# A change to a kernel

A Trainium2 kernel in raw Bass for eight cores. Each change is traced through the code before it is run; then its result is given, and at the end why.

## The inputs

From the reference program:

~~~python
D_MODEL = 1024
BATCH = 8
SEQ = 2048
DEPTH = 2
N_MIXERS = 2
EXPAND = 2
BRANCH_WIDTH = EXPAND * D_MODEL
HG_HEAD_DIM = 128
HG_HEADS = BRANCH_WIDTH // HG_HEAD_DIM
HG_CHUNK = 16
SW_HEAD_DIM = 64
SW_Q_HEADS = BRANCH_WIDTH // SW_HEAD_DIM
SW_KV_HEADS = SW_Q_HEADS // 8
SW_GROUP = SW_Q_HEADS // SW_KV_HEADS
SW_Q_WIDTH = SW_Q_HEADS * SW_HEAD_DIM
SW_KV_WIDTH = SW_KV_HEADS * SW_HEAD_DIM
SW_WINDOW = 128
SW_BLOCK = 128
SW_SCALE = SW_HEAD_DIM ** -0.5
N_A = (DEPTH + 1) // 2
N_B = DEPTH // 2
DEEPNORM_ALPHA = (2.0 * DEPTH) ** 0.25
DEEPNORM_BETA = (8.0 * DEPTH) ** -0.25
LN_EPS = 1e-5
RMS_EPS = 1e-6
ADA_INIT = 0.2
def setup_inputs(seed: int = 0) -> dict:
    key = jax.random.key(seed)
    ks = jax.random.split(key, 13)
    f32 = jnp.float32
    def nrm(k, shape, s):
        return s * jax.random.normal(k, shape, f32)
    sw_in_width = SW_Q_WIDTH + 2 * SW_KV_WIDTH + BRANCH_WIDTH
    return {
        'x': nrm(ks[0], (BATCH, SEQ, D_MODEL), 1.0),
        'c': nrm(ks[1], (BATCH, D_MODEL), 1.0),
        'ada_w': nrm(ks[2], (DEPTH, D_MODEL, 3 * D_MODEL), ADA_INIT * D_MODEL ** -0.5),
        'ada_b': nrm(ks[3], (DEPTH, 3 * D_MODEL), 0.02),
        'ln_g': 1.0 + nrm(ks[4], (DEPTH, D_MODEL), 0.02),
        'ln_b': nrm(ks[5], (DEPTH, D_MODEL), 0.02),
        'hg_w_in': nrm(ks[6], (N_A, D_MODEL, 4 * BRANCH_WIDTH), D_MODEL ** -0.5),
        'hg_w_out': nrm(ks[7], (N_A, BRANCH_WIDTH, D_MODEL), DEEPNORM_BETA * BRANCH_WIDTH ** -0.5),
        'hg_lb_logits': nrm(ks[8], (N_A + 1, BRANCH_WIDTH), 1.0),
        'hg_norm_w': 1.0 + nrm(ks[9], (N_A, HG_HEAD_DIM), 0.02),
        'sw_w_in': nrm(ks[10], (N_B, D_MODEL, sw_in_width), D_MODEL ** -0.5),
        'sw_w_out': nrm(ks[11], (N_B, SW_Q_WIDTH, D_MODEL), DEEPNORM_BETA * SW_Q_WIDTH ** -0.5),
        'sw_sinks': nrm(ks[12], (N_B, SW_Q_HEADS), 0.5),
    }
~~~

## The kernel

This version passes the check below. Parts that the changes do not touch are left out, as marked.

~~~python
import numpy as np
from contextlib import ExitStack
import concourse.bass as bass
import concourse.mybir as mybir
from concourse.bass_utils import run_bass_kernel_spmd
F32 = mybir.dt.float32
BF16 = mybir.dt.bfloat16
AF = mybir.ActivationFunctionType
ALU = mybir.AluOpType
T = 2048
D = 1024
ALPHA = (2.0 * 2) ** 0.25
SLOPES = [float(2.0 ** (-8.0 * (i + 1) / 32)) for i in range(32)]
BIG = 1.0e6
OCTETS = [[(2 * G + par) * 8 + 4 * ih + i for par in range(2) for i in range(4)] for G in range(2) for ih in range(2)]
def build_program():
    nc = bass.Bass("TRN2", target_bir_lowering=False)
    pe, act, dve, pool, sp = nc.tensor, nc.scalar, nc.vector, nc.gpsimd, nc.sync
    def din(name, shape):
        return nc.dram_tensor(name, list(shape), F32, kind="ExternalInput").ap()
    x_d = din("x", [T, D])
    xT_d = din("xT", [4, 128, 8 * 512])
# ... lines 23 to 36 left out
    ident_d = din("ident", [128, 128])
    tri_d = din("tri", [128, 128])
    smask_d = din("smask", [128, 512])
    dist_d = din("dist", [128, 256])
    out_d = nc.dram_tensor("out", [T, D], F32, kind="ExternalOutput").ap()
    with ExitStack() as st:
        def sb(name, shape, dt=F32):
            return st.enter_context(nc.sbuf_tensor("sb_" + name, list(shape), dt))
        def sem(name):
            return st.enter_context(nc.semaphore(name))
        pair01 = st.enter_context(nc.psum_tensor("pair01", [128, 1024], F32))
        pair23 = st.enter_context(nc.psum_tensor("pair23", [128, 1024], F32))
        banks = [pair01[:, 0:512], pair01[:, 512:1024], pair23[:, 0:512], pair23[:, 512:1024]]
        banks += [st.enter_context(nc.psum_tensor(f"bank{i}", [128, 512], F32))[:, :] for i in range(4, 8)]
        ident_f = sb("ident_f", [128, 128])
        ident_b = sb("ident_b", [128, 128], BF16)
        tri_b = sb("tri_b", [128, 128], BF16)
# ... lines 54 to 77 left out
        def f32v(kb, n):
            return arena[:, kb * 256: kb * 256 + n]
        def bf16v(kb, n):
            return arena[:, kb * 256: kb * 256 + n // 2].bitcast(BF16)
# ... lines 82 to 98 left out
        Nst = f32v(89, 1024).rearrange("p (c n) -> p c n", n=128)
        Mst = [bf16v(93 + i, 512).rearrange("p (c n) -> p c n", n=128) for i in range(2)]
        oTf = oT[:, :, :].rearrange("p e t -> p (e t)")
        ada0 = [oTf[:, i * 4096:(i + 1) * 4096].rearrange("p (c n) -> p c n", n=512) for i in range(4)]
        ada1 = [oTf[:, (4 + i) * 4096:(5 + i) * 4096].rearrange("p (c n) -> p c n", n=512) for i in range(4)]
        xTs = [oTf[:, (4 + 2 * i) * 4096:(6 + 2 * i) * 4096].bitcast(F32).rearrange("p (c n) -> p c n", n=512) for i in range(2)]
        xTs += [f32v(61, 4096).rearrange("p (c n) -> p c n", n=512), xTs[0]]
        wo0 = [bf16v(k, 2048).rearrange("p (c n) -> p c n", n=1024) for k in (16, 0, 4, 8, 28, 20, 24, 12)]
        wo1 = [bf16v(k, 4096).rearrange("p (c n) -> p c n", n=1024) for k in (53, 61, 69, 37)]
        xin = [[f32v(k, 1024) for k in (44, 48, 77, 89)], [f32v(k, 1024) for k in (81, 0, 4, 8)]]
        tC = [f32v(40, 1024), f32v(32, 1024)]
        lnp_g = [f32v(81, 1024), f32v(12, 1024)]
        lnp_b = [f32v(85, 1024), f32v(20, 1024)]
        wkv = bf16v(53, 4096).rearrange("p (c n) -> p c n", n=512)
        wq1 = [bf16v(k, 4096).rearrange("p (c n) -> p c n", n=512) for k in (61, 0)]
        wz1 = [bf16v(k, 4096).rearrange("p (c n) -> p c n", n=512) for k in (69, 8)]
        kT = bf16v(20, 4096).rearrange("p (g t) -> p g t", t=T)
        v1 = bf16v(28, 4160).rearrange("p (t g d) -> p t g d", g=4, d=65)
        P = [bf16v(45 + 4 * i, 2048) for i in range(2)]
        szo = [f32v(16 + 2 * i, 512) for i in range(2)]
        otm = [bf16v(93 + i, 512) for i in range(2)]
        Mk = [bf16v(81 + 4 * i, 2048).rearrange("p (b h t) -> p b h t", b=2, h=8) for i in range(2)]
        qTo = [bf16v(k, 2048).rearrange("p (i t) -> p i t", t=512) for k in (77, 89)]
        ld_cst, ld_id, ld_tri, ld_gate, ld_dist = (
            sem("ld_cst"), sem("ld_id"), sem("ld_tri"), sem("ld_gate"), sem("ld_dist"))
        ld_ada0, ld_ada1 = [sem(f"ld_ada0{i}") for i in range(4)], [sem(f"ld_ada1{i}") for i in range(4)]
        ld_xT = [sem(f"ld_xT{i}") for i in range(4)]
        ld_sm, ld_idf = sem("ld_sm"), sem("ld_idf")
        ld_FZ, ld_QV = [sem("ld_FZa"), sem("ld_FZb")], [sem("ld_QVa"), sem("ld_QVb")]
        ld_wo0, ld_wo1 = [sem(f"ld_wo0{j}") for j in range(8)], [sem(f"ld_wo1{j}") for j in range(4)]
        ld_kv, ld_q1, ld_z1 = sem("ld_kv"), [sem("ld_q1a"), sem("ld_q1b")], [sem("ld_z1a"), sem("ld_z1b")]
        ld_x = [sem(f"ld_x{i}") for i in range(4)]
        ld_ln = sem("ld_ln")
        st_x1, st_out = [sem(f"st_x1{i}") for i in range(4)], [sem(f"st_out{i}") for i in range(4)]
# ... lines 133 to 135 left out
        h0a_ok, h0d_ok = sem("h0a_ok"), sem("h0d_ok")
        f_ps, z_ps, q_ps, v_ps = sem("f_ps"), sem("z_ps"), sem("q_ps"), sem("v_ps")
        tr_ps, sc_ps, up_ps, o_ps, n_ps = sem("tr_ps"), sem("sc_ps"), sem("up_ps"), sem("o_ps"), sem("n_ps")
        th_ok, kp_ok, tz_ok, g_ok, am_ok = sem("th_ok"), sem("kp_ok"), sem("tz_ok"), sem("g_ok"), sem("am_ok")
        E2_ok, E1_ok, sq_ok, rl_ok, rs_ok = sem("E2_ok"), sem("E1_ok"), sem("sq_ok"), sem("rl_ok"), sem("rs_ok")
        v_ok = sem("v_ok")
        b_ok, qt_ok, kTt_ok, pm_ok = sem("b_ok"), sem("qt_ok"), sem("kTt_ok"), sem("pm_ok")
        S_ok, u_ok, sz_ok = sem("S_ok"), sem("u_ok"), sem("sz_ok")
# ... lines 144 to 150 left out
        M_ok, p_exp, t1_ok, q1_ok = sem("M_ok"), sem("p_exp"), sem("t1_ok"), sem("q1_ok")
        pm1_ok, sz1_ok, dn_ok, rd_ok, on1_ok, oT1_ok = (
            sem("pm1_ok"), sem("sz1_ok"), sem("dn_ok"), sem("rd_ok"), sem("on1_ok"), sem("oT1_ok"))
        wd_ok = sem("wd_ok")
        def s_step(V, b):
            return 2 * V + b - (V // 16 + 1)
        def no_prev(V):
            return V % 16 == 0
        def q_no(o, tb, i):
            return (o * 4 + tb) * 4 + i
        def pool_gd(U):
            b3 = bb[U % 2].rearrange("p (c t) -> p c t", t=128)
            g3 = gg[U % 4].rearrange("p (c t) -> p c t", t=128)
            if not 0 <= U < 64:
                return
            pool.wait_ge(b_ok, U + 1)
            pool.tensor_tensor(g3, b3, b3[:, :, 63:64].to_broadcast([128, 4, 128]), ALU.subtract).then_inc(gd_ok, 1)
        def pool_kt(U):
            if not 0 <= U < 64:
                return
            pool.wait_ge(E2_ok, U + 1)
            if U >= 4:
                pool.wait_ge(sc_ps, U - 3)
            pool.tensor_tensor(kt[U % 4], kp[U % 4], E2, ALU.mult).then_inc(kt_ok, 1)
# ... lines 175 to 184 left out
        def pool_M(U):
# ... lines 186 to 194 left out
            pool.tensor_tensor(Mst[U % 2][:, lo:4, :], Nst[:, s0 + lo:s0 + 4, :],
                               aa[U % 2][:, lo:4, 0:1].to_broadcast([128, 4 - lo, 128]), ALU.mult).then_inc(M_st, 1)
        def pool_oT(U):
            if not 0 <= U < 64:
# ... lines 199 to 202 left out
            if h >= 8 and h % 2 == 0 and i == 0:
                pool.wait_ge(ada_ps, 5 + (h - 8) // 2)
            pool.tensor_tensor(oT[:, h, i * 512:(i + 1) * 512], uu[U % 4], rs[U % 4], ALU.mult).then_inc(oT_ok, 1)
        def pool_w_FZ(h):
            if h > 15:
                return
            if h >= 2:
                pool.wait_ge(f_ps, 4 * h - 4)
                pool.wait_ge(z_ps, 4 * h - 4)
            pool.dma_start(out=wFZ[h % 2], in_=hgfz_d[h].rearrange("p (a c n) -> p a c n", a=2, n=128)).then_inc(ld_FZ[h % 2], 16)
        def pool_w_QV(h):
            if not 0 <= h <= 15:
                return
            if h >= 2:
                pool.wait_ge(q_ps, 4 * h - 4)
                pool.wait_ge(v_ps, 4 * h - 4)
            pool.dma_start(out=wQV[h % 2], in_=hgqv_d[h].rearrange("p (a c n) -> p a c n", a=2, n=128)).then_inc(ld_QV[h % 2], 16)
        def pool_w_ada(slot, landed, n):
            pool.dma_start(out=slot, in_=adaw_d[n].rearrange("p (c n) -> p c n", n=512)).then_inc(landed, 16)
        late_ada = [4, 5, 6, 7, 8, 9, 10, 11]
        def pool_wo0(j):
            pool.dma_start(out=wo0[j], in_=hgwo_d[j // 2][:, (j % 2) * 2048:(j % 2) * 2048 + 2048].rearrange("p (c n) -> p c n", n=1024)).then_inc(ld_wo0[j], 16)
        def pool_wo1(j):
            pool.dma_start(out=wo1[j], in_=swwo_d[j].rearrange("p (c n) -> p c n", n=1024)).then_inc(ld_wo1[j], 16)
        def pool_w_sw(view, s, n):
            pool.dma_start(out=view, in_=swwi_d[n].rearrange("p (c n) -> p c n", n=512)).then_inc(s, 16)
        def pool_period(h):
# ... lines 230 to 235 left out
            if h == 0:
                pool.wait_ge(h0a_ok, 16)
                pool.wait_ge(h0d_ok, 16)
            if 4 <= h < 8:
                pool.wait_ge(ada_ps, h - 3)
# ... lines 241 to 282 left out
        def pool_norm(L):
            for tt in range(16):
# ... lines 285 to 287 left out
                if tt == 0:
                    pool.wait_ge(ld_ln, 32 * (L + 1))
                pool.tensor_tensor(xa, xa, lnp_g[L], ALU.mult).then_inc(lg_ok, 1)
                pool.wait_ge(lg_ok, i + 1)
                pool.tensor_tensor(xa, xa, lnp_b[L], ALU.add).then_inc(y_ok, 1)
                if L == 0 and tt == 2:
                    pool_w_sw(wkv, ld_kv, 4)
                if L == 0 and tt == 5:
                    pool_w_sw(wq1[0], ld_q1[0], 0)
                if L == 0 and tt == 8:
                    pool_w_sw(wz1[0], ld_z1[0], 5)
        def pool_w(V):
            pool.wait_ge(sz1_ok, V + 1)
            pool.wait_ge(rd_ok, V + 1)
            s3 = szo[V % 2].rearrange("p (h d) -> p h d", d=64)
            pool.tensor_tensor(s3, s3, den[V % 2][:, :].unsqueeze(2).to_broadcast([128, 8, 64]), ALU.mult).then_inc(wd_ok, 1)
        def pool_mixer1():
            for V in range(64):
                pool_w(V)
                if V == 1:
                    pool.wait_ge(c_ps, 32)
                    pool_w_sw(wq1[1], ld_q1[1], 1)
                if V == 2:
                    pool_w_sw(wz1[1], ld_z1[1], 6)
                if V == 5:
                    pool.wait_ge(kv_ps, 16)
                    pool_wo1(0)
                if V == 20:
                    pool_wo1(3)
                if V == 12:
                    pool.wait_ge(q1_ps, q_no(0, 3, 3) + 1)
                    pool_w_sw(wq1[0], ld_q1[0], 2)
                if V == 16:
                    pool.wait_ge(z1_ps, 16)
                    pool_w_sw(wz1[0], ld_z1[0], 7)
                if V == 28:
                    pool.wait_ge(q1_ps, q_no(1, 3, 3) + 1)
                    pool_w_sw(wq1[1], ld_q1[1], 3)
                if V == 32:
                    pool.wait_ge(z1_ps, 32)
                    pool_w_sw(wz1[1], ld_z1[1], 8)
                if V == 44:
                    pool.wait_ge(q1_ps, q_no(2, 3, 3) + 1)
                    pool_wo1(1)
                if V == 48:
                    pool.wait_ge(z1_ps, 48)
                    pool_wo1(2)
        def pool_program():
            pool_w_ada(ada0[0], ld_ada0[0], 0)
            pool_w_ada(ada0[1], ld_ada0[1], 1)
            pool_w_FZ(0)
            pool_w_ada(ada0[2], ld_ada0[2], 2)
            pool_w_ada(ada0[3], ld_ada0[3], 3)
            pool.dma_start(out=ident_b[:], in_=ident_d).then_inc(ld_id, 16)
            pool.dma_start(out=tri_b[:], in_=tri_d).then_inc(ld_tri, 16)
            pool.wait_ge(ld_xT[1], 16)
            pool_w_QV(0)
            pool.wait_ge(ld_xT[2], 16)
            pool_w_FZ(1)
            pool.dma_start(out=distm[:], in_=dist_d).then_inc(ld_dist, 16)
            pool_gd(0)
            pool_kt(0)
            pool_kh(0)
            pool_gd(1)
            pool_kt(1)
            pool_M(0)
            for h in range(17):
                pool_period(h)
            pool.wait_ge(n_ps, 64)
            pool.wait_ge(oT_ok, 64)
            pool_norm(0)
            pool_mixer1()
            pool_norm(1)
        def sp_program():
            sp.dma_start(out=cT[:], in_=cT_d).then_inc(ld_cst, 16)
            sp.dma_start(out=adabT[:], in_=adabT_d.rearrange("p (l a m) -> p l a m", l=2, a=2)).then_inc(ld_cst, 16)
            sp.dma_start(out=lbl[:], in_=lbl_d).then_inc(ld_cst, 16)
            sp.dma_start(out=nw[:], in_=nw_d).then_inc(ld_cst, 16)
            sp.dma_start(out=esink[:], in_=sink_d.partition_broadcast(128)).then_inc(ld_cst, 16)
            sp.dma_start(out=xTs[0], in_=xT_d[0].rearrange("p (c n) -> p c n", n=512)).then_inc(ld_xT[0], 16)
            sp.wait_ge(ld_ada0[3], 16)
            sp.dma_start(out=xTs[1], in_=xT_d[1].rearrange("p (c n) -> p c n", n=512)).then_inc(ld_xT[1], 16)
            sp.dma_start(out=smask[:], in_=smask_d).then_inc(ld_sm, 16)
            sp.wait_ge(ld_xT[1], 16)
            sp.dma_start(out=xTs[2], in_=xT_d[2].rearrange("p (c n) -> p c n", n=512)).then_inc(ld_xT[2], 16)
            sp.wait_ge(h0a_ok, 4)
            sp.wait_ge(h0d_ok, 4)
            sp.dma_start(out=xTs[3], in_=xT_d[3].rearrange("p (c n) -> p c n", n=512)).then_inc(ld_xT[3], 16)
            sp.wait_ge(ld_xT[3], 16)
            sp.dma_start(out=ident_f[:], in_=ident_d).then_inc(ld_idf, 16)
            for L in range(2):
                sp.dma_start(out=g1p[L][:], in_=adab_d[L:L + 1, 2 * D:3 * D].partition_broadcast(128)).then_inc(ld_gate, 16)
            sp.wait_ge(kt_ok, 64)
            sp.wait_ge(am_ok, 64)
            sp.dma_start(out=xin[0][0], in_=x_d[0:128, :]).then_inc(ld_x[0], 16)
            sp.wait_ge(sz_ok, 64)
            sp.dma_start(out=xin[0][1], in_=x_d[128:256, :]).then_inc(ld_x[1], 16)
            sp.wait_ge(o_ps, 64)
# ... lines 386 to 420 left out
        F_BANK, Z_BANK, Q_BANK, V_BANK = (3, 2, 3, 1), (0, 2, 0, 2), (2, 3, 0, 3), (1, 1, 1, 0)
# ... lines 422 to 436 left out
        def pe_F(U, prev, prev_at):
            if not 0 <= U < 64:
                return
            h, i = U // 4, U % 4
            if i == 0:
                pe.wait_ge(ld_FZ[h % 2], 16 * (h // 2 + 1))
            if h == 0:
                pe.wait_ge(h0a_ok, 4 * i + 4)
                pe.wait_ge(h0d_ok, 4 * i + 4)
            if prev_at > 0:
                pe.wait_ge(prev, prev_at)
            for dc in range(8):
                mm = pe.matmul(banks[F_BANK[i]], wFZ[h % 2][:, 0, dc, :], hT[:, dc, i * 512:(i + 1) * 512],
                               start=(dc == 0), stop=(dc == 7))
            mm.then_inc(f_ps, 1)
        def pe_Z(U, prev, prev_at):
            if not 0 <= U < 64:
                return
            h, i = U // 4, U % 4
            if prev_at > 0:
                pe.wait_ge(prev, prev_at)
            for dc in range(8):
                mm = pe.matmul(banks[Z_BANK[i]], wFZ[h % 2][:, 1, dc, :], hT[:, dc, i * 512:(i + 1) * 512],
                               start=(dc == 0), stop=(dc == 7))
            mm.then_inc(z_ps, 1)
        def pe_Q(U, prev, prev_at):
            if not 0 <= U < 64:
                return
            h, i = U // 4, U % 4
            if prev_at > 0:
                pe.wait_ge(prev, prev_at)
            for dc in range(8):
                mm = pe.matmul(banks[Q_BANK[i]], wQV[h % 2][:, 0, dc, :], hT[:, dc, i * 512:(i + 1) * 512],
                               start=(dc == 0), stop=(dc == 7))
            mm.then_inc(q_ps, 1)
        def pe_V(U, prev, prev_at):
            if not 0 <= U < 64:
                return
            h, i = U // 4, U % 4
            if i == 0:
                pe.wait_ge(ld_QV[h % 2], 16 * (h // 2 + 1))
            if prev_at > 0:
                pe.wait_ge(prev, prev_at)
            for t in range(4):
                for dc in range(8):
                    mm = pe.matmul(banks[V_BANK[i]][:, t * 128:(t + 1) * 128], hT[:, dc, (4 * i + t) * 128:(4 * i + t + 1) * 128],
                                   wQV[h % 2][:, 1, dc, :], start=(dc == 0), stop=(dc == 7))
            mm.then_inc(v_ps, 1)
# ... lines 485 to 595 left out
        def pe_start():
            pe.wait_ge(cbc_ok, 1)
            for j in range(4):
                pe.wait_ge(ld_ada0[j], 16)
                w = ada0[j]
                for m in range(4):
                    for dc in range(8):
                        mm = pe.matmul(banks[7][:, j * 4 + m:j * 4 + m + 1], w[:, dc, m * 128:(m + 1) * 128],
                                       cactb[:, dc:dc + 1], start=(dc == 0), stop=(dc == 7))
            mm.then_inc(mod_ps, 1)
        def pe_first():
            pe.wait_ge(ld_FZ[0], 16)
            pe_F(0, th_ok, 0)
            pe_Z(0, th_ok, 0)
            pe_F(1, th_ok, 0)
            pe_Z(1, th_ok, 2)
            pe_V(0, th_ok, 0)
            pe_Q(0, sz_ok, 2)
            pe_F(2, th_ok, 1)
            pe_Z(2, sz_ok, 1)
            pe_F(3, v_ok, 1)
            pe_Z(3, qt_ok, 1)
            pe_F(4, th_ok, 3)
        def pe_out(L, tt):
            i = L * 16 + tt
            for nb in range(2):
                if tt >= 2:
                    pe.wait_ge(gm_ok, 2 * (i - 2) + nb + 1)
                for e in range(16):
                    if L == 0 and tt % 4 == 0 and nb == 0 and e == 0:
                        pe.wait_ge(oT_ok, 61 + tt // 4)
                    if L == 1 and nb == 0 and e == 0:
                        pe.wait_ge(oT1_ok, 48 + tt + 1)
                    if L == 0 and tt == 0 and nb == 0 and e % 2 == 0:
                        pe.wait_ge(ld_wo0[e // 2], 16)
                    if L == 1 and tt == 0 and nb == 0 and e % 4 == 0:
                        pe.wait_ge(ld_wo1[e // 4], 16)
                    w = wo0[e // 2][:, e % 2, :] if L == 0 else wo1[e // 4][:, e % 4, :]
                    mm = pe.matmul(banks[(tt % 2) * 2 + nb], oT[:, e, tt * 128:(tt + 1) * 128], w[:, nb * 512:(nb + 1) * 512],
                                   start=(e == 0), stop=(e == 15))
                mm.then_inc(c_ps, 1)
        def pe_tp(tt):
# ... lines 638 to 643 left out
            mm.then_inc(tp_ps, 1)
        def pe_q1(o, tb, i):
            n = q_no(o, tb, i)
            if tb == 0 and i == 0:
                pe.wait_ge(ld_q1[o % 2], 16 * (o // 2 + 1))
            if o == 0 and tb == 0:
                pe.wait_ge(h1_ok, 128)
                if i >= 2:
                    pe.wait_ge(q1_ok, n - 1)
            elif n > 0:
                pe.wait_ge(q1_ok, n)
            for dc in range(8):
                mm = pe.matmul(banks[6 + (i % 2 if n < 4 else 0)], wq1[o % 2][:, dc, i * 128:(i + 1) * 128], hT[:, dc, tb * 512:(tb + 1) * 512],
                               start=(dc == 0), stop=(dc == 7))
            mm.then_inc(q1_ps, 1)
# ... lines 659 to 663 left out
        def pe_k(m, G, tb):
            if m == 0:
                pe.wait_ge(ld_kv, 16)
            pe_kv_free(m)
            pe.wait_ge(h1_ok, 32 * (tb + 1))
            for dc in range(8):
                mm = pe.matmul(banks[m % 4], wkv[:, dc, G * 128:(G + 1) * 128], hT[:, dc, tb * 512:(tb + 1) * 512],
                               start=(dc == 0), stop=(dc == 7))
            mm.then_inc(kv_ps, 1)
        def pe_v(m, p):
            pe_kv_free(m)
            pe.wait_ge(h1_ok, 16 * (p + 1))
            for k in range(2):
                tt = 2 * p + k
                for dc in range(8):
                    mm = pe.matmul(banks[m % 4][:, k * 256:(k + 1) * 256], hT[:, dc, tt * 128:(tt + 1) * 128], wkv[:, dc, 256:512],
                                   start=(dc == 0), stop=(dc == 7))
            mm.then_inc(kv_ps, 1)
        def pe_z1(o, qb):
            V = o * 16 + qb
            if qb == 0:
                pe.wait_ge(ld_z1[o % 2], 16 * (o // 2 + 1))
            if V >= 2:
                pe.wait_ge(sz1_ok, V - 1)
            for dc in range(8):
                mm = pe.matmul(banks[4 + V % 2], hT[:, dc, qb * 128:(qb + 1) * 128], wz1[o % 2][:, dc, :],
                               start=(dc == 0), stop=(dc == 7))
            mm.then_inc(z1_ps, 1)
        def pe_s1(o, qb, b):
            V = o * 16 + qb
            n = s_step(V, b)
            if qb % 4 == 0:
                pe.wait_ge(q1_ok, q_no(o, qb // 4, 3) + 1)
            if n > 0:
                pe.wait_ge(p_exp, n)
            else:
                pe.wait_ge(kv_ok, 16)
            kc = (qb - 1 + b) * 128
            q_ = qTo[(V // 4) % 2][:, :, (qb % 4) * 128:(qb % 4 + 1) * 128]
            for par in range(2):
                mm = pe.matmul(banks[par].rearrange("p (i t) -> p i t", t=128),
                               kT[par * 64:par * 64 + 64, o // 2, kc:kc + 128], q_[par * 64:par * 64 + 64], start=True, stop=True)
            mm.then_inc(s_ps, 1)
        def pe_pv(o, qb):
            V = o * 16 + qb
            pe.wait_ge(pm1_ok, s_step(V, 1) + 1)
            if V > 0:
                pe.wait_ge(on1_ok, V)
            for par in range(2):
                for i in range(4):
                    for b in range(1 if no_prev(V) else 0, 2):
                        c0 = ((b * 2 + par) * 4 + i) * 128
                        mm = pe.matmul(banks[2 + par][:, i * 65:(i + 1) * 65], P[V % 2][:, c0:c0 + 128],
                                       v1[:, qb - 1 + b, (o // 2) * 2 + par, :], start=(b == 0 or no_prev(V)), stop=(b == 1))
            mm.then_inc(pv_ps, 1)
        def pe_t1(V):
            tv = banks[7][:, 0:256].bitcast(BF16)
            pe.wait_ge(on1_ok, V + 1)
            if V > 0:
                pe.wait_ge(oT1_ok, V)
            for t in range(4):
                mm = pe.transpose(tv[:, t * 128:(t + 1) * 128], otm[V % 2][:, t * 128:(t + 1) * 128], ident_b[:])
            mm.then_inc(t1_ps, 1)
        def pe_mixer1():
            for V in range(64):
                o, qb = V // 16, V % 16
                if not no_prev(V):
                    pe_s1(o, qb, 0)
                pe_z1(o, qb)
                pe_s1(o, qb, 1)
                if V < 60:
                    pe_q1((V + 4) // 16, ((V + 4) // 4) % 4, V % 4)
                if V >= 2:
                    pe_t1(V - 2)
                if V >= 1:
                    pe_pv((V - 1) // 16, (V - 1) % 16)
            pe_t1(62)
            pe_pv(3, 15)
            pe_t1(63)
        def pe_program():
            pe.wait_ge(set_ok, 1)
            pe_start()
            pe_first()
            pe.wait_ge(ld_id, 16)
            for h in range(17):
                pe_period(h)
            pe.wait_ge(ld_idf, 16)
            for tt in range(16):
                pe_out(0, tt)
                if tt >= 2 and tt < 15:
                    pe_tp(tt - 2)
            pe_tp(13)
            for m in range(4):
                pe_k(m, m % 2, m // 2)
            pe_tp(14)
            for m in range(4, 6):
                pe_k(m, m % 2, m // 2)
            pe_v(6, 0)
            pe_tp(15)
            for p in range(1, 6):
                pe_v(6 + p, p)
            for i in range(4):
                pe_q1(0, 0, i)
            pe_k(12, 0, 3)
            pe_k(13, 1, 3)
            pe_v(14, 6)
            pe_v(15, 7)
            pe_mixer1()
            for tt in range(16):
                pe_out(1, tt)
        def act_h0(b):
            act.wait_ge(ld_xT[b], 16)
            for dc in range(0, 8, 2):
                act.activation(hT[:, dc, b * 512:(b + 1) * 512], xTs[b][:, dc, :], AF.Identity,
                               bias=modfm[0][:, 0, dc:dc + 1], scale=modfm[0][:, 1, dc:dc + 1]).then_inc(h0a_ok, 1)
        def act_tF(U):
            if not 0 <= U < 64:
                return
            act.wait_ge(f_ps, U + 1)
            if U >= 4:
                act.wait_ge(kt_ok, U - 3)
            act.activation(kp[U % 4], banks[F_BANK[U % 4]], AF.Tanh, scale=-0.5).then_inc(th_ok, 1)
        def act_kp(U):
            if not 0 <= U < 64:
                return
            act.wait_ge(th_ok, U + 1)
            act.activation(kp[U % 4], kp[U % 4], AF.Copy, bias=0.5, scale=0.5).then_inc(kp_ok, 1)
        def act_tZ(U):
            if not 0 <= U < 64:
                return
            act.wait_ge(z_ps, U + 1)
            if U > 0:
                act.wait_ge(sz_ok, U)
            act.activation(tz, banks[Z_BANK[U % 4]], AF.Tanh, scale=0.5).then_inc(tz_ok, 1)
        def act_g(U):
            if not 0 <= U < 64:
                return
            act.wait_ge(kp_ok, U + 1)
            if U >= 4:
                act.wait_ge(qt_ok, U - 3)
                act.wait_ge(kh_ok, U - 3)
            h = U // 4
            act.activation(gg[U % 4], kp[U % 4], AF.Ln, bias=1.0, scale=lbm1[:, h:h + 1]).then_inc(g_ok, 1)
        def act_E2(U):
            if not 0 <= U < 64:
                return
            act.wait_ge(gd_ok, U + 1)
            if U > 0:
                act.wait_ge(kt_ok, U)
            act.activation(E2, gg[U % 4], AF.Exp, scale=-1.0).then_inc(E2_ok, 1)
        def act_E1(U):
            if not 0 <= U < 64:
                return
            act.wait_ge(E2_ok, U + 1)
            act.activation(gg[U % 4], gg[U % 4], AF.Exp).then_inc(E1_ok, 1)
        def act_aa(U):
            if not 0 <= U < 64:
                return
            b3 = bb[U % 2].rearrange("p (c t) -> p c t", t=128)
            act.wait_ge(b_ok, U + 1)
            if U >= 2:
                act.wait_ge(M_st, U - 1)
                act.wait_ge(S_ok, 4 * (U - 1))
            act.activation(aa[U % 2][:, :, :], b3[:, :, 63::64], AF.Exp).then_inc(am_ok, 1)
# ... lines 828 to 888 left out
        def act_tp(tt):
            act.wait_ge(tp_ps, tt + 1)
            if tt == 0:
                act.wait_ge(mod_ok, 2)
                act.wait_ge(ada_ok, 8)
            for dc in range(8):
                act.activation(hT[:, dc, tt * 128:(tt + 1) * 128], banks[4 + (tt % 2) * 2 + dc // 4][:, (dc % 4) * 128:(dc % 4 + 1) * 128],
                               AF.Identity, bias=modfm[1][:, 0, dc:dc + 1], scale=modfm[1][:, 1, dc:dc + 1]).then_inc(h1_ok, 1)
        def act_norm(L, tt):
            i = L * 16 + tt
            xa = xin[L][tt % 4]
            act.wait_ge(mv_ok, i + 1)
            if i > 0:
                act.wait_ge(nmr_ok, i)
            act.activation(smC[:, 0:1], mvC[:, 1:2], AF.Ln, bias=1e-5, scale=1.0).then_inc(lv_ok, 1)
            act.wait_ge(lv_ok, i + 1)
            act.activation(smC[:, 1:2], smC[:, 0:1], AF.Exp, scale=-0.5).then_inc(rstd_ok, 1)
            act.wait_ge(nmr_ok, i + 1)
            act.activation(xa, xa, AF.Identity, bias=smC[:, 2:3], scale=smC[:, 1:2]).then_inc(nrm_ok, 1)
        def act_q1(o, tb, i):
            n = q_no(o, tb, i)
            act.wait_ge(q1_ps, n + 1)
            if n < 8:
                act.wait_ge(st_x1[2 + n // 4], 64)
                act.wait_ge(tp_ps, 15 + n // 4)
            else:
                act.wait_ge(s_ps, s_step((n // 4 - 2) * 4 + 3, 1) + 1)
            act.activation(qTo[(n // 4) % 2][:, i, :], banks[6 + (i % 2 if n < 4 else 0)], AF.Copy).then_inc(q1_ok, 1)
        def act_M(o, h):
            if h == 0 and o < 2:
                act.wait_ge(y_ok, 16)
                act.wait_ge(ld_dist, 16)
            if h == 0 and o >= 2:
                act.wait_ge(pm1_ok, s_step(16 * o - 17, 1) + 1)
            act.activation(Mk[o % 2][:, :, h, :], distm[:, :].rearrange("p (b t) -> p b t", t=128),
                           AF.Exp, scale=-SLOPES[OCTETS[o][h]]).then_inc(M_ok, 1)
        def act_p(V, b):
            n = s_step(V, b)
            act.wait_ge(s_ps, n + 1)
            if V >= 2:
                act.wait_ge(pv_ps, V - 1)
            if V == 0:
                act.wait_ge(st_x1[0], 64)
                act.wait_ge(st_x1[1], 64)
            act.activation(P[V % 2][:, b * 1024:(b + 1) * 1024], pair01[:, :], AF.Exp, scale=0.125).then_inc(p_exp, 1)
        def act_mixer1():
            for h in range(8):
                act_M(0, h)
            for V in range(64):
                o = V // 16
                if not no_prev(V):
                    act_p(V, 0)
                act.wait_ge(z1_ps, V + 1)
                if V >= 2:
                    act.wait_ge(on1_ok, V - 1)
                act.activation(szo[V % 2], banks[4 + V % 2], AF.Tanh, scale=0.5).then_inc(t1_ok, 1)
                act_p(V, 1)
                if V < 60:
                    act_q1((V + 4) // 16, ((V + 4) // 4) % 4, V % 4)
                if o < 3 and V % 2 == 0:
                    act_M(o + 1, (V % 16) // 2)
        def act_program():
            act.wait_ge(ld_cst, 80)
            act.activation(cact[:], cT[:], AF.Silu).then_inc(cact_ok, 1)
            act.wait_ge(ldiff_ok, 1)
            act.activation(oml[:], lbm1[:], AF.Sigmoid, scale=-1.0).then_inc(oml_ok, 1)
            act.activation(esink[:], esink[:], AF.Exp).then_inc(esink_ok, 1)
            act.wait_ge(lbm1_ok, 1)
            act.wait_ge(esink_ok, 1)
            act.wait_ge(mod_ok, 2)
            act_h0(0)
            act_tF(0)
            act_kp(0)
            act_tZ(0)
            act_h0(1)
            act_tF(1)
            act_tZ(1)
            act_g(0)
            act_kp(1)
            act_E2(0)
            act_E1(0)
            act_aa(0)
            act_h0(2)
            act_tF(2)
            act_tZ(2)
            act_kp(2)
            act_h0(3)
            act_tF(3)
            act_tZ(3)
            act_g(1)
            act_kp(3)
            act_E2(1)
            act_g(2)
            act_g(3)
            act_E1(1)
            act_tF(4)
            act_tZ(4)
            for h in range(17):
                act_period(h)
            for tt in range(16):
                if tt >= 2:
                    act_tp(tt - 2)
                act_norm(0, tt)
            act_tp(14)
            act_tp(15)
            for i in range(4):
                act_q1(0, 0, i)
            act_mixer1()
            for tt in range(16):
                act_norm(1, tt)
        def dve_h0(b):
            dve.wait_ge(ld_xT[b], 16)
            for dc in range(1, 8, 2):
                dve.tensor_scalar(hT[:, dc, b * 512:(b + 1) * 512], xTs[b][:, dc, :],
                                  modfm[0][:, 1, dc:dc + 1], modfm[0][:, 0, dc:dc + 1], ALU.mult, ALU.add).then_inc(h0d_ok, 1)
        def dve_V(U):
            if not 0 <= U < 64:
                return
            dve.wait_ge(v_ps, U + 1)
            if U >= 8:
                dve.wait_ge(o_ps, U - 7)
            dve.tensor_copy(v_tm[U % 8].rearrange("p t n -> p (t n)"), banks[V_BANK[U % 4]]).then_inc(v_ok, 1)
        def dve_sz(U):
            if not 0 <= U < 64:
                return
            dve.wait_ge(tz_ok, U + 1)
            if U >= 5:
                dve.wait_ge(u_ok, U - 4)
            dve.scalar_tensor_tensor(sz[U % 5], tz, 1.0, banks[Z_BANK[U % 4]], ALU.add, ALU.mult).then_inc(sz_ok, 1)
        def dve_scan(U):
            if not 0 <= U < 64:
                return
            dve.wait_ge(g_ok, U + 1)
            if U >= 2:
                dve.wait_ge(gd_ok, U - 1)
                dve.wait_ge(am_ok, U - 1)
            dve.tensor_tensor_scan(bb[U % 2], smask[:], gg[U % 4], 0.0, ALU.mult, ALU.add).then_inc(b_ok, 1)
        def dve_qt(U):
            if not 0 <= U < 64:
                return
            h = U // 4
            dve.wait_ge(q_ps, U + 1)
            dve.wait_ge(E1_ok, U + 1)
            if U >= 2:
                dve.wait_ge(o_ps, U - 1)
            dve.scalar_tensor_tensor(qt[U % 2], banks[Q_BANK[U % 4]], oml[:, h:h + 1], gg[U % 4], ALU.mult, ALU.mult).then_inc(qt_ok, 1)
        def dve_kT(U):
            if not 0 <= U < 64:
                return
            dve.wait_ge(tr_ps, U + 1)
            if U >= 2:
                dve.wait_ge(up_ps, U - 1)
            dve.tensor_copy(ktT[U % 2], banks[5][:, 0:256].bitcast(BF16)).then_inc(kTt_ok, 1)
# ... lines 1042 to 1128 left out
        def dve_norm(L, tt):
            i = L * 16 + tt
            xa = xin[L][tt % 4]
            if tt == 0 and L == 0:
                dve.wait_ge(o_ps, 64)
            if tt == 0 and L == 1:
                dve.wait_ge(pv_ps, 64)
            for nb in range(2):
                dve.wait_ge(c_ps, 2 * i + nb + 1)
                if i > 0:
                    dve.wait_ge(res_ok, i)
                dve.tensor_tensor(tC[L][:, nb * 512:(nb + 1) * 512], banks[(tt % 2) * 2 + nb],
                                  g1p[L][:, nb * 512:(nb + 1) * 512], ALU.mult).then_inc(gm_ok, 1)
            dve.wait_ge(ld_x[tt % 4], 16 * (L * 4 + tt // 4 + 1))
            dve.wait_ge(gm_ok, 2 * i + 2)
            dve.scalar_tensor_tensor(xa, xa, ALPHA, tC[L], ALU.mult, ALU.add).then_inc(res_ok, 1)
            dve.wait_ge(res_ok, i + 1)
            dve.bn_stats(stC[:, 0, :], xa[:, 0:512])
            dve.bn_stats(stC[:, 1, :], xa[:, 512:1024]).then_inc(bs_ok, 1)
            dve.wait_ge(bs_ok, i + 1)
            if i > 0:
                dve.wait_ge(lv_ok, i)
            dve.bn_aggr(mvC[:], stC[:, :, :].rearrange("p a b -> p (a b)")).then_inc(mv_ok, 1)
            dve.wait_ge(rstd_ok, i + 1)
            if i > 0:
                dve.wait_ge(nrm_ok, i)
            dve.tensor_scalar(smC[:, 2:3], mvC[:, 0:1], smC[:, 1:2], -1.0, ALU.mult, ALU.mult).then_inc(nmr_ok, 1)
        def dve_p(V, b):
            n = s_step(V, b)
            o = V // 16
            dve.wait_ge(p_exp, n + 1)
            if V % 16 == 0:
                dve.wait_ge(M_ok, 8 * o + 8)
            p_ = P[V % 2][:, b * 1024:(b + 1) * 1024]
            dve.tensor_tensor(p_, p_, Mk[o % 2][:, 1 - b, :, :].rearrange("p h t -> p (h t)"), ALU.mult).then_inc(pm1_ok, 1)
        def dve_o(V):
            nv = pair23[:, :].rearrange("p (a x) -> p a x", x=512)[:, :, 0:260].rearrange("p a (i d) -> p a i d", d=65)
            dve.wait_ge(wd_ok, V + 1)
            if V >= 2:
                dve.wait_ge(t1_ps, V - 1)
            dve.tensor_tensor(otm[V % 2].rearrange("p (a i d) -> p a i d", i=4, d=64), nv[:, :, :, 0:64],
                              szo[V % 2].rearrange("p (a i d) -> p a i d", i=4, d=64), ALU.mult).then_inc(on1_ok, 1)
        def dve_den(V):
            o = V // 16
            dv = pair23[:, :].rearrange("p (a x) -> p a x", x=512)[:, :, 64:324].rearrange("p a (i d) -> p a i d", d=65)[:, :, :, 0]
            d_ = den[V % 2]
            dve.wait_ge(pv_ps, V + 1)
            if V >= 2:
                dve.wait_ge(wd_ok, V - 1)
            dve.scalar_tensor_tensor(d_[:, :].rearrange("p (a i) -> p a i", i=4), dv, 2.0,
                                     esink[:, o * 8:(o + 1) * 8].rearrange("p (a i) -> p a i", i=4),
                                     ALU.mult, ALU.add).then_inc(dn_ok, 1)
            dve.wait_ge(dn_ok, V + 1)
            dve.reciprocal(d_[:, :], d_[:, :]).then_inc(rd_ok, 1)
        def dve_t1(V):
            o, qb = V // 16, V % 16
            dve.wait_ge(t1_ps, V + 1)
            dve.tensor_copy(oT[:, o * 4:o * 4 + 4, qb * 128:(qb + 1) * 128],
                            banks[7][:, 0:256].bitcast(BF16).rearrange("p (e t) -> p e t", t=128)).then_inc(oT1_ok, 1)
        def dve_mixer1():
            dve.wait_ge(c_ps, 32)
            dve.memset(v1[:, :, :, 64:65], 1.0)
            for m in range(16):
                dve.wait_ge(kv_ps, m + 1)
                if m < 6 or 12 <= m < 14:
                    tb = m // 2 if m < 6 else 3
                    dve.tensor_copy(kT[:, m % 2, tb * 512:(tb + 1) * 512], banks[m % 4]).then_inc(kv_ok, 1)
                else:
                    p = m - 6 if m < 12 else m - 8
                    dve.tensor_copy(v1[:, 2 * p:2 * p + 2, :, 0:64],
                                    banks[m % 4].rearrange("p (t g d) -> p t g d", t=2, d=64)).then_inc(kv_ok, 1)
            for V in range(64):
                if not no_prev(V):
                    dve_p(V, 0)
                if V >= 2:
                    dve_o(V - 2)
                dve.wait_ge(t1_ok, V + 1)
                dve.scalar_tensor_tensor(szo[V % 2], szo[V % 2], 1.0, banks[4 + V % 2], ALU.add, ALU.mult).then_inc(sz1_ok, 1)
                dve_p(V, 1)
                if V >= 2:
                    dve_t1(V - 2)
                if V >= 1:
                    dve_den(V - 1)
            dve_o(62)
            dve_t1(62)
            dve_den(63)
            dve_o(63)
            dve_t1(63)
        def dve_program():
            dve.memset(onesm[:], 1.0 / 128.0)
            dve.memset(pT[0], 0.0)
            dve.memset(pT[1], 0.0).then_inc(set_ok, 1)
            dve.wait_ge(cact_ok, 1)
            dve.tensor_copy(cactb[:], cact[:])
            dve.tensor_copy(cbc[:], cact[:, :].unsqueeze(2).to_broadcast([128, 8, 128])).then_inc(cbc_ok, 1)
            dve.tensor_tensor(lbm1[:, :].unsqueeze(2), lbl[:, :, 0:1], lbl[:, :, 1:2], ALU.subtract).then_inc(ldiff_ok, 1)
            dve.tensor_scalar(nwh[:], nw[:], 0.5, None, ALU.mult)
            dve.wait_ge(oml_ok, 1)
            dve.tensor_scalar(lbm1[:], oml[:], -1.0, None, ALU.mult).then_inc(lbm1_ok, 1)
            dve.wait_ge(esink_ok, 1)
            dve.tensor_scalar(esink[:], esink[:], 2.0, None, ALU.mult).then_inc(esink2_ok, 1)
            dve.wait_ge(esink2_ok, 1)
            dve.wait_ge(mod_ps, 1)
            for part in range(2):
                dve.scalar_tensor_tensor(modfm[0][:, part, :], banks[7][:, part * 8:part * 8 + 8], float(part),
                                         adabT[:, 0, part, :], ALU.add, ALU.add).then_inc(mod_ok, 1)
            dve.wait_ge(mod_ok, 2)
            dve_h0(0)
            dve_sz(0)
            dve_h0(1)
            dve_sz(1)
            dve.wait_ge(ld_sm, 16)
            dve_scan(0)
            dve_V(0)
            dve_qt(0)
            dve_h0(2)
            dve_sz(2)
            dve_h0(3)
            dve_sz(3)
            dve_scan(1)
            dve.wait_ge(ld_tri, 16)
            dve_kT(0)
            for h in range(17):
                dve_period(h)
            for tt in range(16):
                dve_norm(0, tt)
            dve_mixer1()
            for tt in range(16):
                dve_norm(1, tt)
        sp_program()
        pool_program()
        pe_program()
        act_program()
        dve_program()
    return nc
_CACHE = {}
# ... lines 1265 to 1282 left out
    def row_blocks(w):
        return f(np.asarray(w).reshape(4, 4, 128, 1024).transpose(0, 2, 1, 3).reshape(4, 128, 4096))
# ... lines 1285 to 1326 left out
~~~

## The check

Each version is built for the chip and then run in the instruction-level simulator with its race detector on. The run must end, and the outputs must be finite and agree with the reference within bounds. A version can fail by a data race, a semaphore race, a deadlock, NaN or inf, wrong values, a read of memory that it has not written, or a refusal by the build. The simulator fills memory that was never written with NaN and refuses most reads of bytes that still belong to an earlier tile.

## Change 1, to the kernel above

~~~diff
--- before.py
+++ after.py
@@ -102,7 +102,8 @@
         ada0 = [oTf[:, i * 4096:(i + 1) * 4096].rearrange("p (c n) -> p c n", n=512) for i in range(4)]
         ada1 = [oTf[:, (4 + i) * 4096:(5 + i) * 4096].rearrange("p (c n) -> p c n", n=512) for i in range(4)]
         xTs = [oTf[:, (4 + 2 * i) * 4096:(6 + 2 * i) * 4096].bitcast(F32).rearrange("p (c n) -> p c n", n=512) for i in range(2)]
-        xTs += [f32v(61, 4096).rearrange("p (c n) -> p c n", n=512), xTs[0]]
+        xTs += [f32v(61, 4096).rearrange("p (c n) -> p c n", n=512),
+                oTf[:, 0:8192].bitcast(F32).rearrange("p (c n) -> p c n", n=512)]
         wo0 = [bf16v(k, 2048).rearrange("p (c n) -> p c n", n=1024) for k in (16, 0, 4, 8, 28, 20, 24, 12)]
         wo1 = [bf16v(k, 4096).rearrange("p (c n) -> p c n", n=1024) for k in (53, 61, 69, 37)]
         xin = [[f32v(k, 1024) for k in (44, 48, 77, 89)], [f32v(k, 1024) for k in (81, 0, 4, 8)]]
@@ -115,7 +116,7 @@
         kT = bf16v(20, 4096).rearrange("p (g t) -> p g t", t=T)
         v1 = bf16v(28, 4160).rearrange("p (t g d) -> p t g d", g=4, d=65)
         P = [bf16v(45 + 4 * i, 2048) for i in range(2)]
-        szo = [f32v(16 + 2 * i, 512) for i in range(2)]
+        szo = [f32v(k, 512) for k in (16, 18, 95)]
         otm = [bf16v(93 + i, 512) for i in range(2)]
         Mk = [bf16v(81 + 4 * i, 2048).rearrange("p (b h t) -> p b h t", b=2, h=8) for i in range(2)]
         qTo = [bf16v(k, 2048).rearrange("p (i t) -> p i t", t=512) for k in (77, 89)]
@@ -123,7 +124,7 @@
             sem("ld_cst"), sem("ld_id"), sem("ld_tri"), sem("ld_gate"), sem("ld_dist"))
         ld_ada0, ld_ada1 = [sem(f"ld_ada0{i}") for i in range(4)], [sem(f"ld_ada1{i}") for i in range(4)]
         ld_xT = [sem(f"ld_xT{i}") for i in range(4)]
-        ld_sm, ld_idf = sem("ld_sm"), sem("ld_idf")
+        ld_sm, ld_idf, mod_half = sem("ld_sm"), sem("ld_idf"), sem("mod_half")
         ld_FZ, ld_QV = [sem("ld_FZa"), sem("ld_FZb")], [sem("ld_QVa"), sem("ld_QVb")]
         ld_wo0, ld_wo1 = [sem(f"ld_wo0{j}") for j in range(8)], [sem(f"ld_wo1{j}") for j in range(4)]
         ld_kv, ld_q1, ld_z1 = sem("ld_kv"), [sem("ld_q1a"), sem("ld_q1b")], [sem("ld_z1a"), sem("ld_z1b")]
@@ -217,6 +218,8 @@
                 pool.wait_ge(q_ps, 4 * h - 4)
                 pool.wait_ge(v_ps, 4 * h - 4)
             pool.dma_start(out=wQV[h % 2], in_=hgqv_d[h].rearrange("p (a c n) -> p a c n", a=2, n=128)).then_inc(ld_QV[h % 2], 16)
+        def pool_xT(b):
+            pool.dma_start(out=xTs[b], in_=xT_d[b].rearrange("p (c n) -> p c n", n=512)).then_inc(ld_xT[b], 16)
         def pool_w_ada(slot, landed, n):
             pool.dma_start(out=slot, in_=adaw_d[n].rearrange("p (c n) -> p c n", n=512)).then_inc(landed, 16)
         late_ada = [4, 5, 6, 7, 8, 9, 10, 11]
@@ -299,7 +302,7 @@
         def pool_w(V):
             pool.wait_ge(sz1_ok, V + 1)
             pool.wait_ge(rd_ok, V + 1)
-            s3 = szo[V % 2].rearrange("p (h d) -> p h d", d=64)
+            s3 = szo[V % 3].rearrange("p (h d) -> p h d", d=64)
             pool.tensor_tensor(s3, s3, den[V % 2][:, :].unsqueeze(2).to_broadcast([128, 8, 64]), ALU.mult).then_inc(wd_ok, 1)
         def pool_mixer1():
             for V in range(64):
@@ -333,17 +336,20 @@
                     pool.wait_ge(z1_ps, 48)
                     pool_wo1(2)
         def pool_program():
+            pool.dma_start(out=ident_b[:], in_=ident_d).then_inc(ld_id, 16)
+            pool.dma_start(out=tri_b[:], in_=tri_d).then_inc(ld_tri, 16)
             pool_w_ada(ada0[0], ld_ada0[0], 0)
             pool_w_ada(ada0[1], ld_ada0[1], 1)
+            pool_w_ada(ada0[2], ld_ada0[2], 2)
+            pool_xT(0)
+            pool_w_ada(ada0[3], ld_ada0[3], 3)
             pool_w_FZ(0)
-            pool_w_ada(ada0[2], ld_ada0[2], 2)
-            pool_w_ada(ada0[3], ld_ada0[3], 3)
-            pool.dma_start(out=ident_b[:], in_=ident_d).then_inc(ld_id, 16)
-            pool.dma_start(out=tri_b[:], in_=tri_d).then_inc(ld_tri, 16)
-            pool.wait_ge(ld_xT[1], 16)
+            pool_xT(1)
             pool_w_QV(0)
-            pool.wait_ge(ld_xT[2], 16)
+            pool_xT(2)
             pool_w_FZ(1)
+            pool.wait_ge(mod_half, 1)
+            pool_xT(3)
             pool.dma_start(out=distm[:], in_=dist_d).then_inc(ld_dist, 16)
             pool_gd(0)
             pool_kt(0)
@@ -364,15 +370,7 @@
             sp.dma_start(out=lbl[:], in_=lbl_d).then_inc(ld_cst, 16)
             sp.dma_start(out=nw[:], in_=nw_d).then_inc(ld_cst, 16)
             sp.dma_start(out=esink[:], in_=sink_d.partition_broadcast(128)).then_inc(ld_cst, 16)
-            sp.dma_start(out=xTs[0], in_=xT_d[0].rearrange("p (c n) -> p c n", n=512)).then_inc(ld_xT[0], 16)
-            sp.wait_ge(ld_ada0[3], 16)
-            sp.dma_start(out=xTs[1], in_=xT_d[1].rearrange("p (c n) -> p c n", n=512)).then_inc(ld_xT[1], 16)
             sp.dma_start(out=smask[:], in_=smask_d).then_inc(ld_sm, 16)
-            sp.wait_ge(ld_xT[1], 16)
-            sp.dma_start(out=xTs[2], in_=xT_d[2].rearrange("p (c n) -> p c n", n=512)).then_inc(ld_xT[2], 16)
-            sp.wait_ge(h0a_ok, 4)
-            sp.wait_ge(h0d_ok, 4)
-            sp.dma_start(out=xTs[3], in_=xT_d[3].rearrange("p (c n) -> p c n", n=512)).then_inc(ld_xT[3], 16)
             sp.wait_ge(ld_xT[3], 16)
             sp.dma_start(out=ident_f[:], in_=ident_d).then_inc(ld_idf, 16)
             for L in range(2):
@@ -602,20 +600,23 @@
                     for dc in range(8):
                         mm = pe.matmul(banks[7][:, j * 4 + m:j * 4 + m + 1], w[:, dc, m * 128:(m + 1) * 128],
                                        cactb[:, dc:dc + 1], start=(dc == 0), stop=(dc == 7))
+                if j == 1:
+                    mm.then_inc(mod_half, 1)
             mm.then_inc(mod_ps, 1)
         def pe_first():
             pe.wait_ge(ld_FZ[0], 16)
             pe_F(0, th_ok, 0)
             pe_Z(0, th_ok, 0)
+            pe_V(0, th_ok, 0)
             pe_F(1, th_ok, 0)
             pe_Z(1, th_ok, 2)
-            pe_V(0, th_ok, 0)
-            pe_Q(0, sz_ok, 2)
             pe_F(2, th_ok, 1)
             pe_Z(2, sz_ok, 1)
             pe_F(3, v_ok, 1)
-            pe_Z(3, qt_ok, 1)
+            pe_Z(3, sz_ok, 2)
+            pe_Q(0, sz_ok, 4)
             pe_F(4, th_ok, 3)
+            pe.wait_ge(th_ok, 4)
         def pe_out(L, tt):
             i = L * 16 + tt
             for nb in range(2):
@@ -731,14 +732,15 @@
                     pe_s1(o, qb, 0)
                 pe_z1(o, qb)
                 pe_s1(o, qb, 1)
-                if V < 60:
-                    pe_q1((V + 4) // 16, ((V + 4) // 4) % 4, V % 4)
+                if V < 59:
+                    pe_q1((V + 5) // 16, ((V + 5) // 4) % 4, (V + 5) % 4)
                 if V >= 2:
                     pe_t1(V - 2)
                 if V >= 1:
                     pe_pv((V - 1) // 16, (V - 1) % 16)
+            pe_pv(3, 15)
             pe_t1(62)
-            pe_pv(3, 15)
+            pe_out(1, 0)
             pe_t1(63)
         def pe_program():
             pe.wait_ge(set_ok, 1)
@@ -768,8 +770,9 @@
             pe_k(13, 1, 3)
             pe_v(14, 6)
             pe_v(15, 7)
+            pe_q1(0, 1, 0)
             pe_mixer1()
-            for tt in range(16):
+            for tt in range(1, 16):
                 pe_out(1, tt)
         def act_h0(b):
             act.wait_ge(ld_xT[b], 16)
@@ -939,12 +942,12 @@
                 if not no_prev(V):
                     act_p(V, 0)
                 act.wait_ge(z1_ps, V + 1)
-                if V >= 2:
-                    act.wait_ge(on1_ok, V - 1)
-                act.activation(szo[V % 2], banks[4 + V % 2], AF.Tanh, scale=0.5).then_inc(t1_ok, 1)
+                if V >= 3:
+                    act.wait_ge(on1_ok, V - 2)
+                act.activation(szo[V % 3], banks[4 + V % 2], AF.Tanh, scale=0.5).then_inc(t1_ok, 1)
                 act_p(V, 1)
-                if V < 60:
-                    act_q1((V + 4) // 16, ((V + 4) // 4) % 4, V % 4)
+                if V < 59:
+                    act_q1((V + 5) // 16, ((V + 5) // 4) % 4, (V + 5) % 4)
                 if o < 3 and V % 2 == 0:
                     act_M(o + 1, (V % 16) // 2)
         def act_program():
@@ -959,25 +962,25 @@
             act_h0(0)
             act_tF(0)
             act_kp(0)
+            act_h0(1)
             act_tZ(0)
-            act_h0(1)
+            act_g(0)
+            act_h0(2)
             act_tF(1)
-            act_tZ(1)
-            act_g(0)
             act_kp(1)
             act_E2(0)
+            act_tZ(1)
+            act_h0(3)
             act_E1(0)
             act_aa(0)
-            act_h0(2)
             act_tF(2)
+            act_kp(2)
             act_tZ(2)
-            act_kp(2)
-            act_h0(3)
+            act_g(1)
             act_tF(3)
-            act_tZ(3)
-            act_g(1)
             act_kp(3)
             act_E2(1)
+            act_tZ(3)
             act_g(2)
             act_g(3)
             act_E1(1)
@@ -993,6 +996,7 @@
             act_tp(15)
             for i in range(4):
                 act_q1(0, 0, i)
+            act_q1(0, 1, 0)
             act_mixer1()
             for tt in range(16):
                 act_norm(1, tt)
@@ -1167,7 +1171,7 @@
             if V >= 2:
                 dve.wait_ge(t1_ps, V - 1)
             dve.tensor_tensor(otm[V % 2].rearrange("p (a i d) -> p a i d", i=4, d=64), nv[:, :, :, 0:64],
-                              szo[V % 2].rearrange("p (a i d) -> p a i d", i=4, d=64), ALU.mult).then_inc(on1_ok, 1)
+                              szo[V % 3].rearrange("p (a i d) -> p a i d", i=4, d=64), ALU.mult).then_inc(on1_ok, 1)
         def dve_den(V):
             o = V // 16
             dv = pair23[:, :].rearrange("p (a x) -> p a x", x=512)[:, :, 64:324].rearrange("p a (i d) -> p a i d", d=65)[:, :, :, 0]
@@ -1203,17 +1207,16 @@
                 if V >= 2:
                     dve_o(V - 2)
                 dve.wait_ge(t1_ok, V + 1)
-                dve.scalar_tensor_tensor(szo[V % 2], szo[V % 2], 1.0, banks[4 + V % 2], ALU.add, ALU.mult).then_inc(sz1_ok, 1)
+                dve.scalar_tensor_tensor(szo[V % 3], szo[V % 3], 1.0, banks[4 + V % 2], ALU.add, ALU.mult).then_inc(sz1_ok, 1)
                 dve_p(V, 1)
                 if V >= 2:
                     dve_t1(V - 2)
                 if V >= 1:
                     dve_den(V - 1)
             dve_o(62)
+            dve_den(63)
             dve_t1(62)
-            dve_den(63)
             dve_o(63)
-            dve_t1(63)
         def dve_program():
             dve.memset(onesm[:], 1.0 / 128.0)
             dve.memset(pT[0], 0.0)
@@ -1234,20 +1237,20 @@
                                          adabT[:, 0, part, :], ALU.add, ALU.add).then_inc(mod_ok, 1)
             dve.wait_ge(mod_ok, 2)
             dve_h0(0)
+            dve_h0(1)
             dve_sz(0)
-            dve_h0(1)
+            dve.wait_ge(ld_sm, 16)
+            dve_V(0)
+            dve_scan(0)
+            dve_h0(2)
             dve_sz(1)
-            dve.wait_ge(ld_sm, 16)
-            dve_scan(0)
-            dve_V(0)
-            dve_qt(0)
-            dve_h0(2)
+            dve_h0(3)
             dve_sz(2)
-            dve_h0(3)
-            dve_sz(3)
             dve_scan(1)
             dve.wait_ge(ld_tri, 16)
             dve_kT(0)
+            dve_sz(3)
+            dve_qt(0)
             for h in range(17):
                 dve_period(h)
             for tt in range(16):
@@ -1255,6 +1258,8 @@
             dve_mixer1()
             for tt in range(16):
                 dve_norm(1, tt)
+                if tt == 0:
+                    dve_t1(63)
         sp_program()
         pool_program()
         pe_program()
~~~

### Trace

1. The hunks in order.
- `xTs[3]` moves from `xTs[0]` to `oTf[:, 0:8192]`.
- `szo` gains a third slot at KiB 95 and is indexed `V % 3` in Pool, ACT and DVE.
- `mod_half` is a new semaphore, raised by PE after `j == 1`.
- The four `xT` loads move from SP to Pool. SP loses its waits around them, and Pool is reordered, with `wait_ge(mod_half, 1)` before `pool_xT(3)`.
- `pe_first` is reordered: V0 moves up, Z3 waits `sz_ok` 2, Q0 goes late with `sz_ok` 4, and a `th_ok` 4 wait is added at the end.
- `pe_q1`/`act_q1` run one step further ahead (V+5). The mixer-1 tail is reordered, and `pe_out(1, 0)` goes before `pe_t1(63)`.
- The ACT prologue is reordered.
- The DVE tail and prologue are reordered. `dve_t1(63)` moves after `dve_norm(1, 0)`.

2. `xTs[3]`. Columns 0:8192 in BF16 are 16 KiB, or 4096 F32, and are exactly `ada0[0]` and `ada0[1]`. Does a matmul still read them when the load writes? `mod_half` is attached to the last matmul of j=1, and the Trainium skill's TensorE page says matmuls complete in program order, so all 64 reads of slots 0 and 1 are done. The later writer `pool_oT` (heads 0 to 3) comes behind `pool.wait_ge(h0a_ok, 16)` and the matching `h0d_ok` wait in period 0. No overlap remains on those lines.

3. `xTs[0]` and `xTs[1]` occupy `oTf` columns 16384 to 32767, past `ada0`, which ends at 16383. Dropping SP's `ld_ada0[3]` wait therefore exposes nothing there. `xTs[2]` is arena KiB 61 to 77. ACT and DVE now run fewer stages before `h0(2)` than before. ACT's tF1, kp1, E2(0), tZ1 can run before DVE's `h0(2)`, but in the old order they preceded ACT's own `h0(2)`, which reads the same buffer. Their outputs therefore could not lie in it.

4. Can Pool block at `mod_half`? PE needs `cbc_ok`, `ld_ada0[0]` and `ld_ada0[1]`. Both loads are issued above the wait, and `cbc_ok` depends on ACT's `cact_ok`, fed by SP's five constant loads (80). Pool passes.

5. PSUM banks in the new `pe_first`, with F=(3,2,3,1), Z=(0,2,0,2), Q0=2, V0=1.
- F0 writes bank 3, Z0 bank 0, V0 bank 1 and F1 bank 2.
- Z1 (bank 2) waits `th_ok` 2, so tF(1) has read it.
- F2 (bank 3) waits `th_ok` 1.
- Z2 (bank 0) waits `sz_ok` 1.
- F3 (bank 1) waits `v_ok` 1.
- Z3 (bank 2) waits `sz_ok` 2.
- Q0 (bank 2) waits `sz_ok` 4, so sz(3) must have read Z3.
- F4 (bank 3) waits `th_ok` 3.

Every reuse is guarded, and the guard for Q0 is necessary.

6. Can those waits be met? DVE's new order is h0(0), h0(1), sz(0), V(0), scan(0), h0(2), sz(1), h0(3), sz(2), scan(1), `wait_ge(ld_tri, 16)`, kT(0), sz(3), qt(0).
- sz(0) needs `tz_ok` 1; ACT issues tZ(0) after h0(1), and Z0 is already issued.
- V(0) needs `v_ps` 1, early on PE.
- scan(0) needs `g_ok` 1: ACT reaches g(0) after tZ(0) with `kp_ok` 1.
- h0(2) needs `ld_xT[2]`, issued by Pool without a preceding wait.
- sz(1) needs tZ(1). ACT has tF(1), kp(1), E2(0) before it. E2(0) needs `gd_ok` 1 from Pool, which needs `b_ok` 1 from scan(0), which is done. tZ(1) waits `sz_ok` 1, which is reached.
- h0(3) needs `ld_xT[3]`, free after `mod_half`.
- sz(2) needs tZ(2), which waits `z_ps` 3 and `sz_ok` 2. Z2 waits only `sz_ok` 1, so `sz_ok` becomes 3.
- scan(1) needs `g_ok` 2, and g(1) follows tZ(2). It is reached, and `b_ok` becomes 2.

7. kT(0) comes next: `dve.wait_ge(tr_ps, U + 1)` is `tr_ps >= 1`. Who raises it first? `tr_ps` belongs to the PE transpose step, whose definition and callers lie in the left-out lines. The printed PE stream is `pe_start()`, `pe_first()`, the `ld_id` wait, then `pe_period(h)`. Neither `pe_start` nor `pe_first`, both printed whole, nor the printed helpers that they call, contains a transpose or touches `tr_ps`. The first transpose can therefore come only from `pe_period(0)`, after the whole of `pe_first`.

8. Does PE get through `pe_first` while DVE sits in kT(0)? Z3 passes, since `sz_ok` is 3 and 2 is asked. Then `pe_Q(0, sz_ok, 4)` executes `pe.wait_ge(sz_ok, 4)`. The fourth increment is from `dve_sz(3)`, now placed behind `dve_kT(0)` on the same in-order queue. DVE waits for `tr_ps` 1, PE waits for `sz_ok` 4, and neither increment can be issued.

9. Could another engine break that cycle? `sz_ok` is raised in the printed `dve_sz` on DVE, and `dve_sz(3)` has only this call in the prologue; a later `dve_period` call lies behind kT(0) too. ACT can produce tZ(3), because `z_ps` 4 and `sz_ok` 3 are available, but it does not raise `sz_ok`. Pool has no PSUM access and so cannot supply the transposed data. In the old order sz(3) preceded kT(0), and Q0 asked for only `sz_ok` 2. The two moves together close the loop on every schedule.

10. Remaining places, briefly. `szo[2]` covers KiB 95 to 97, just above `otm[1]`, which ends at 95. The arena size is in left-out lines, so whether 97 KiB fits is unseen. ACT's wait `on1_ok` ≥ V−2 matches three slots: V=3 reuses slot 0 after `dve_o(0)`. The Tanh on `banks[4 + V % 2]` is ordered by `z1_ps`, and PE's own reuse by `sz1_ok` V−1.

11. The q1 shift at V=3 loads q index 8, which writes `qTo[0]`. `act_q1` waits `s_ps` for `s_step(3, 1) + 1`, and at V=3 ACT has just passed `act_p(3, 1)`, which waits the same value. No block arises there. In the tail, `pe_out(1, 0)` writes banks 0 and 1 and waits `oT1_ok` 49. By then blocks up to 62 give 63 after `dve_t1(62)`, and `dve_t1(63)` after `dve_norm(1, 0)` needs only PE's `pe_t1(63)`.

12. Weighing. The cycle of steps 7 to 9 is met in the prologue, before any mixer work, and does not depend on timing. The unseen arena bound could only matter as a build refusal and is not shown by the printed lines. No race was found ahead of the cycle in the prologue. The forecast is a deadlock between DVE at `dve_kT(0)` and PE at `pe_Q(0, sz_ok, 4)`.

Verdict before the run: it deadlocks (chance of passing: 3 in 100).

### Result

The version deadlocked.

~~~text
DeadlockException: Deadlock detected!
simulate(): machine quiescent with 5 timeline(s) still parked — deadlock:
  Core 0: PE waits for DVE, DVE waits for PE.
  Core 0: PE is stuck at I-1948 (EventSemaphore, just before kernel.py:467): sz_ok (Sem194) is 3 and must be >= 4. DVE I-15883 (TensorScalarPtr, kernel.py:1021) would add 1, but comes 3 instructions after I-15880, where DVE is stuck; 60 more instructions would add to it.
  Core 0: DVE is stuck at I-15880 (EventSemaphore, just before kernel.py:1045): tr_ps (Sem172) is 0 and must be >= 1. PE I-1973 (Matmult, kernel.py:491) would add 1, but comes 25 instructions after I-1948, where PE is stuck; 63 more instructions would add to it.
  Core 0: SP is stuck at I-53 (EventSemaphore, just before kernel.py:380): kt_ok (Sem196) is 2 and must be >= 64. PL I-249 (TensorTensor, kernel.py:175) would add 1, but comes 16 instructions after I-233, where PL is stuck; 61 more instructions would add to it.
  Core 0: PL is stuck at I-233 (EventSemaphore, just before kernel.py:196): S_ok (Sem192) is 0 and must be >= 3. DVE I-15889 (TensorCopy, kernel.py:1073) would add 1, but comes 9 instructions after I-15880, where DVE is stuck; 255 more instructions would add to it.
  Core 0: ACT is stuck at I-12878 (EventSemaphore, just before kernel.py:788): f_ps (Sem168) is 4 and must be >= 5. PE I-1966 (Matmult, kernel.py:447) would add 1, but comes 18 instructions after I-1948, where PE is stuck; 59 more instructions would add to it.
~~~

## Trying a fix

Steps 7 to 9 of the trace found this fault. PE's `sz_ok` wait, 3 against 4, is `pe_Q(0, sz_ok, 4)`; DVE's `tr_ps` wait, 0 against 1, is `dve_kT(0)`, ahead of `dve_sz(3)`. That call must precede kT(0), yet follow `dve_scan(1)`, since tZ(3) stands behind E2(1).

~~~diff
--- before.py
+++ after.py
@@ -1248,7 +1248,7 @@
             dve_sz(2)
             dve_scan(1)
+            dve_sz(3)
             dve.wait_ge(ld_tri, 16)
             dve_kT(0)
-            dve_sz(3)
             dve_qt(0)
             for h in range(17):
~~~

ACT was already at tF(4), so tZ(3) had run and `dve_sz(3)` can raise `sz_ok` to 4. PE then issues Q0, F4 and the transposes for kT(0); the kept guard still protects Z3 in bank 2. The risk lies in left-out period code, which must order the next writer of bank 2 after `dve_qt(0)`, and in mixer 1 and its tail, not yet run. Their printed waits recount cleanly, so a pass is likelier. Chance of passing: 77 in 100.

The patched version passed the check.

The pass confirms that the cycle is gone and that no further fault shows in the periods, mixer 1 or its tail, which the failing run never reached; it was not run on a chip. The patch cures the fault with every wait kept. It gives up only the place of `dve_kT(0)` ahead of `dve_sz(3)`. The forecast's remark about the next writer of bank 2 was a guess at left-out lines.

## Why change 1 failed

The rule is in-order issue: an increment that sits behind a wait cannot satisfy what that wait depends on. Before the change, `dve_sz(3)` stood ahead of `dve_kT(0)`, so every `sz_ok` count that PE asked for in `pe_first` came before DVE's first wait on a transpose. The Trainium skill calls VectorE's queue strict FIFO and lists an unsatisfiable set of waits as a cause of hangs. A chip would therefore hang too (not run).

The trace in hindsight. The forecast was right, by the reported cause. Steps 7 to 9 decided it and hold.

Step 7 placed the first transpose in left-out `pe_period` code; the message confirms that it lies after PE's stuck wait. Step 3's closing inference rests on the old order, because the buffer definitions are left out. Step 10 left the arena size open; the patched version keeps `szo[2]` and passed, which settles it for the check. The failing run did not reach the mixer-1 and tail code of steps 10 and 11; the patched version ran through it and passed.

To carry over. When a change raises or moves a wait on one in-order queue, or reorders the producer's queue, find the instruction that gives the last count. Check that no wait ahead of it depends, directly or through another queue, on an instruction behind the first wait.
